# A change to a kernel

A Trainium2 kernel in raw Bass. Each change is traced through the code before it is run; then its result is given, and at the end why.

## The inputs

From the reference program:

~~~python
D_MODEL = 1024
BATCH = 1
SEQ = 256
DEPTH = 1
D_FF = 2816
PLE_DIM = 256
HG_HEADS = 4
HG_KDIM = 128
HG_VDIM = 128
HG_FDIM = HG_HEADS * HG_KDIM
HG_WIDTH = HG_HEADS * HG_VDIM
CHUNK = 64
MLA_HEADS = 4
Q_LORA = 256
KV_LORA = 128
NOPE_DIM = 128
ROPE_DIM = 64
V_DIM = 128
QK_DIM = NOPE_DIM + ROPE_DIM
MLA_WIDTH = MLA_HEADS * V_DIM
QBLOCK = 128
ROPE_THETA = 10000.0
MIX_WIDTH = HG_WIDTH + MLA_WIDTH
IN_SIZES = (HG_FDIM, HG_FDIM, HG_WIDTH, HG_WIDTH, Q_LORA, KV_LORA, ROPE_DIM)
IN_WIDTH = sum(IN_SIZES)
EPS = 1e-6
POOL_GROUPS = 4
POOL_WINDOWS = (2, 4, 8, 16)
POOL_GROUP_W = 128
POOL_W = POOL_GROUPS * POOL_GROUP_W
POOL_OUT_GROUP_W = D_MODEL // POOL_GROUPS
ATTN_HEADS = 16
HEAD_DIM = 64
ATTN_W = ATTN_HEADS * HEAD_DIM
Q_BLOCK = 128
N_BRANCH = 2
IN_W = POOL_W + 3 * ATTN_W + ATTN_HEADS + N_BRANCH * D_MODEL
PEER_HEADS = 8
N_KEYS = 128
N_EXPERTS = N_KEYS * N_KEYS
PEER_HALF = 128
PEER_KEY_DIM = 2 * PEER_HALF
PEER_TOPK = 16
TOK_CHUNK = 128
N_MOD = 6
def setup_inputs(seed=0):
    out = dict(first_inputs(seed))
    for name, value in second_inputs(seed + 1).items():
        if name != "x":
            out[name + "_2"] = value
    return out
def setup_inputs(seed=0):
    import zlib
    import numpy as np
    out = dict(_drawn_inputs(seed))
    spreads = {}
    factors = {'ln_ffn1': 4.16,
     'ln_mix': 2.889,
     'hg_out_norm': 4.942,
     'q_a_norm': 8.0,
     'kv_a_norm': 7.815,
     'ln_ffn2': 5.098,
     'ln_ple': 64.0,
     'norm1_g_2': 4.739,
     'pool_scale_2': 6.008,
     'norm2_g_2': 31.832,
     'final_g_2': 7.905}
    for name, (base, spread) in spreads.items():
        noise = np.random.default_rng([zlib.crc32(name.encode()), seed]).standard_normal(out[name].shape)
        drawn = base * np.exp(spread * noise) if base else spread * noise
        out[name] = __import__('jax').numpy.asarray(drawn.astype(out[name].dtype))
    for name, factor in factors.items():
        out[name] = (out[name] * factor).astype(out[name].dtype)
    return out
~~~

## The kernel

This version passes the check below. Parts that the changes do not touch are left out, as marked.

~~~python
from contextlib import ExitStack
import numpy as np
import concourse.bass as bass
from concourse import mybir
P = 128
T = 256
TB = T // P
D = 1024
C = D // P
FF = 2816
FC = FF // P
FB = FF // T
HH = 4
ROPE = 64
QK = 128 + ROPE
# ... lines 16 to 25 left out
BANKS = 4
# ... lines 27 to 81 left out
    at, out = 0, {}
# ... lines 83 to 93 left out
class Chain:
    def __init__(self, eng, sem, apart):
        self.eng, self.sem, self.waited, self.n, self.turn = eng, sem, apart, 0, 0
    def __call__(self, ins, apart=False):
        self.n += 1
        ins.then_inc(self.sem, 1)
# ... lines 100 to 109 left out
def program(nc, a, out):
    with ExitStack() as ctx:
        sems = {}
        def S(name):
            if name not in sems:
                sems[name] = ctx.enter_context(nc.semaphore(name))
            return sems[name]
        def sb(name, shape, dt=F32):
            return ctx.enter_context(nc.sbuf_tensor(name, shape, dt))
        ps = ctx.enter_context(nc.psum_tensor("ps", [P, 8, 512], F32))
        ring = sb("ring", [P, RAW, SLOT])
        vec = sb("vec", [P, N_VEC])
        con = sb("con", [P, N_CON])
        small = sb("small", [P, N_SMALL])
        keys = sb("keys", [P, 2 * PH, P])
        wf = sb("wf", [P, C, 96])
        lev_mask = sb("lev_mask", [P, LEVELS + 1, P], I32)
        inv_count = sb("inv_count", [P, 4, T])
        h = sb("h", [P, C, T])
        sq = sb("sq", [P, C, T])
        ones = sb("ones", [P, P])
        zeros = sb("zeros", [P, P])
# ... lines 132 to 138 stand in the diff
        lb = sb("lb", [P, 8, HH])
        cos = sb("cos", [ROPE, T])
        sin = sb("sin", [ROPE, T])
        with nc.sbuf_tensor("rows_w", [P, 4, 2 * D], F32) as rows_w:
            pass
        whi = sb("whi", [P, TILES, TILE], F32R)
        wlo = sb("wlo", [P, TILES, TILE], F32R)
        with nc.sbuf_tensor("rows_x", [P, 2, 2 * D], F32) as rows_x:
            pass
        nh = sb("nh", [P, C, T], F32R)
        nl = sb("nl", [P, C, T], F32R)
        with nc.sbuf_tensor("arena", [P, ARENA], F32) as arena:
            pass
        gh = sb("gh", [P, FC, T], F32R)
        gl = sb("gl", [P, FC, T], F32R)
# ... lines 154 to 162 left out
        def V(name, j=0, n=1):
            lo = VEC[name][0] + j
            return vec[:, lo:lo + n]
# ... lines 166 to 168 left out
        ident = K("ident")
# ... lines 170 to 187 left out
        hg, ho = heads(m["g"], HH), heads(m["o"], HH)
        csq, osq, ostd = sq[:, 0:3, :], sq[:, 0:HH, :], sq[:, HH:C, :]
        cq, cqn = heads(m["cq"], 3), heads(m["cqn"], 3)
# ... lines 191 to 199 left out
        ga, gb, o2 = heads(s["ga"], C), heads(s["gb"], C), sq
        at = 0
# ... lines 202 to 318 left out
        def _(pe):
            mm = nc.tensor.matmul
            def bank(n, turn=0):
                if n >= BANKS:
                    pe.wait_ge(S("banks_freed"), turn + (n - BANKS + 1))
# ... lines 324 to 328 left out
            def features(n, turn=0, split_at=None, between=None):
                r = bank(n, turn)
                for t in range(2):
# ... lines 332 to 344 left out
                    if between and t == 0:
                        between()
            def tokens(n):
                r = bank(n)
# ... lines 349 to 353 left out
                for b in range(TB):
                    for k in range(C):
                        cols = slice(b * P, (b + 1) * P)
# ... lines 357 to 361 left out
            def modulation(n, turn=0):
                pe.wait_ge(S("mod_summed"), turn + (n + MOD_RING))
                for j in range(2 * MOD_RING):
                    to = ps[:, 7, 2 * n + j:2 * n + j + 1] if isinstance(turn, int) else \
                        ps[:, 7, bass.ds(turn * 2 + (2 * n + j), 1)]
                    last = mm(to, mod_sum[:, j // 2, (j % 2) * P:(j % 2 + 1) * P], ones[:, 0:1], start=True, stop=True)
                last.then_inc(S("mod_read"), 1)
# ... lines 369 to 381 stand in the diff
                for j in range(1, 4):
                    features(n + j)
                with pe.Fori(1, turns) as i:
                    for j in range(4):
                        features(n + j, i * 4)
                        if j == 1:
                            modulation(mod - MOD_RING, i * 2)
# ... lines 389 to 391 left out
                for j in range(C):
                    r = bank(first + j)
# ... lines 394 to 407 left out
                    if j == 0:
                        modulation(mod + (turns - 1) * MOD_RING)
                    if j == 6:
                        modulation(mod + turns * MOD_RING)
                    if j >= 2:
# ... lines 413 to 424 stand in the diff
                    if extra:
                        extra(j)
# ... lines 427 to 431 left out
                square_sum(m, C - 2)
                square_sum(m, C - 1)
# ... lines 434 to 446 stand in the diff
            def values(n, value, probs):
                pe.wait_ge(S("probs_ready"), n + 1)
                for hd in range(4):
                    nc.tensor.transpose(ps[:, 5, hd * P:(hd + 1) * P], probs[:, hd * P:(hd + 1) * P], ident)
                for b in range(TB):
                    for hd in range(4):
                        at = 512 + hd * T + b * P
                        last = nc.tensor.transpose(ps[:, 6 + b, hd * P:(hd + 1) * P], probs[:, at:at + P], ident)
# ... lines 455 to 458 left out
                for hd in range(4):
                    last = value(hd)
                last.then_inc(S("attended"), 1)
            pe.wait_ge(S("constants"), 2)
            keep_busy(36, bank=5)
# ... lines 464 to 470 stand in the diff
                if n == 0:
                    pe.wait_ge(S("std_ready"), 2)
                else:
                    pe.wait_ge(S("level_read"), n)
                for hd in range(HH):
                    for b in range(TB):
                        at = slice(b * P, (b + 1) * P)
# ... lines 478 to 480 left out
            def latent(n):
                if 2 <= n <= 10:
                    pe.wait_ge(S("latent_copied"), n - 1)
# ... lines 484 to 498 stand in the diff
                        last = mm(to[0:width, j, :], w_q_up[:, k, hd * QK + off:hd * QK + off + width],
                                  cqn[:, k, :], start=(k == 0), stop=(k == 1))
                last.then_inc(S("latent_ready"), 1)
            def k_up(n):
                to = latent(n)
                if n == 5:
                    pe.wait_ge(S("latent_normed"), 2)
                for j in range(2):
                    last = mm(to[:, j, :], w_kv_up[:, (n - 5) * 2 + j, 0:P], cqn[:, 2, :], start=True, stop=True)
                last.then_inc(S("latent_ready"), 1)
            def v_up(n):
                to = latent(n)
                b = n - 7
                mm(to.rearrange("p t n -> p (t n)"), cqn[:, 2, b * P:(b + 1) * P], w_kv_up[:, :, P:2 * P],
                   start=True, stop=True).then_inc(S("latent_ready"), 1)
            def swapped(n):
                to = latent(n)
                j = (n - 9) * 2
                if n == 9:
                    pe.wait_ge(S("latent_copied"), 9)
                if n == 11:
                    pe.wait_ge(S("rotated"), 1)
                width = min(2, HH + 1 - j) * T
                mm(to.rearrange("p t n -> p (t n)")[0:ROPE, 0:width], K("swap", ROPE),
                   xr[0:ROPE, j:j + width // T, :], start=True, stop=True).then_inc(S("latent_ready"), 1)
# ... lines 524 to 529 left out
            features(S_IN + 5)
            level(1, hqf, hk)
            tokens(S_IN + 6)
# ... lines 533 to 538 stand in the diff
            features(S_IN + 8)
            k_up(5)
# ... lines 541 to 549 left out
            keep_busy(4, bank=3)
            level(6, hqf, hk)
            swapped(11)
            keep_busy(8, bank=3)
            level(7, hqf, hk)
            keep_busy(10, bank=3)
            pe.wait_ge(S("level_operands"), LEVELS + 2)
            pe.wait_ge(S("level_read"), LEVELS + 1)
            for hd in range(HH):
# ... lines 559 to 562 left out
            for hd in range(HH):
                to = ps[:, hd // 2, (hd % 2) * T:(hd % 2 + 1) * T]
                cols = slice(hd * P, (hd + 1) * P)
                mm(to[:, 0:P], hv[:, 0, cols], scT[:, hd, 0, :], start=True, stop=True)
                mm(to[:, P:T], hv[:, 1, cols], scT[:, hd, 1, :], start=True, stop=False)
                last = mm(to[:, P:T], hv[:, 0, cols], sc7[:, hd, :], start=False, stop=True)
# ... lines 569 to 577 stand in the diff
                return mm(to, rot[0:ROPE, hd, at], rot[0:ROPE, HH, 0:upto], start=False, stop=True)
            def mla_value(hd):
                to = ps[:, 5 + hd // 2, (hd % 2) * T:(hd % 2 + 1) * T]
                pt = m["prT"]
                cols = slice(hd * P, (hd + 1) * P)
                mm(to[:, 0:P], va[:, 0, cols], pt[:, cols], start=True, stop=True)
# ... lines 584 to 591 stand in the diff
            pe.wait_ge(S("hg_gated"), 1)
            residual(S_OUT, 2, 2)
# ... lines 594 to 605 left out
            def forget():
                pe.wait_ge(S("shifted"), C)
                pe.wait_ge(S("ple_added"), 4)
                for k in range(C):
                    last = mm(ps[0:96, 5, 0:T], wf[:, k, :], sq[:, k, :], start=(k == 0), stop=(k == C - 1))
                last.then_inc(S("forget_ready"), 1)
            for base, step in ((S_IN2, features), (S_IN2 + 4, features), (S_IN2 + 8, tokens)):
                for j in range(4):
                    if base == S_IN2 and j == 0:
                        step(base, split_at=5)
# ... lines 616 to 621 stand in the diff
                    head = 4 * group + hd
                    return mm(to, qp[:, head, b * P:(b + 1) * P], kp[:, head, 0:(b + 1) * P], start=True, stop=True)
                return score
            def fa_value(group):
                def value(hd):
                    head = 4 * group + hd
                    rows = slice((hd % 2) * AD, (hd % 2 + 1) * AD)
                    to = ps[rows, 4, (hd // 2) * T:(hd // 2 + 1) * T]
                    pt, cols = s["prT"], slice(head * AD, (head + 1) * AD)
# ... lines 631 to 634 left out
                return value
            pe.wait_ge(S("decay_rows"), 4)
            pe.wait_ge(S("banks_freed"), S_IN2 + 12)
            slot = S_IN2 + 12
            rest = attention(1, fa_score(0), fa_value(0), s["pr"])
            for group in range(4):
                for j in range(2):
                    features(slot)
                    slot += 1
                pe.wait_ge(S("attended_read"), group + 1)
                keep_busy(12, bank=4)
                rest()
                if group < 3:
                    rest = attention(group + 2, fa_score(group + 1), fa_value(group + 1), s["pr"])
# ... lines 649 to 701 left out
            for b in range(4):
                mm(ps[:, 4 + b, :], zeros[:, :], zeros[:, :].unsqueeze(1).to_broadcast([P, 4, P]), start=True, stop=False,
                   skip_group_check=True)
# ... lines 705 to 710 left out
            def weigh(g):
# ... lines 712 to 717 left out
                mm(ps[:, acc + 1, :], diagonal(g), rows[:, D + 512:2 * D], start=False, stop=False,
                   skip_group_check=True).then_inc(S("weighed"), 1)
# ... lines 720 to 722 left out
        def _(act):
# ... lines 724 to 729 left out
            def square(m, c):
# ... lines 731 to 736 left out
                if m:
                    act.wait_ge(S("sum_ready"), m)
                scale = coef[:, 3 * C + c:3 * C + c + 1] if m == 4 else 1.0
                fn(sq[:, c, :], h[:, c, :], ACT.Square, scale=scale).then_inc(S("squared"), 1)
            def plain_square(c):
# ... lines 742 to 748 stand in the diff
                    act.wait_ge(S("scaled"), k * C + c + 1)
                    fn(nh[:, c, :], sq[:, c, :], ACT.Identity, bias=mod[:, first + c:first + c + 1]
                       ).then_inc(S("high_x"), 1)
                act.wait_ge(S("low_x"), (6 + 2 * k) * C)
                for c in range(C):
                    fn(sq[:, c, :], sq[:, c, :], ACT.Identity, bias=mod[:, first + c:first + c + 1]
                       ).then_inc(S("shifted"), 1)
            def high(tile, turn=0):
                slot = tile // 2
                if tile % 2 == 0:
                    act.wait_ge(S(f"landed{slot % RAW}"), turn * (16 // RAW) + 16 * (slot // RAW + 1))
# ... lines 760 to 762 left out
                fn(whi[:, tile % TILES, :], ring[:, slot % RAW, at:at + TILE], ACT.Copy).then_inc(S("high_w"), 1)
# ... lines 764 to 770 left out
            def high_x(c, x=sq):
# ... lines 772 to 788 left out
            def sines():
                act.wait_ge(S("angle"), 1)
                own(fn(sin[:, :], ang[:, 0, :], ACT.Sin))
                fn(cos[:, :], ang[:, 0, :], ACT.Sin, scale=0.5).then_inc(S("sines"), 1)
            def gate(n, b, before, turn=0):
# ... lines 794 to 796 left out
                fn(silu[:, :, :], pair(n % BANKS), ACT.Silu).then_inc(S("silu_ready"), 1)
# ... lines 798 to 823 left out
            def copied(slot, *ins):
                ins[-1].then_inc(S("banks_freed"), 1)
            act.wait_ge(S("banks_freed"), S_IN)
            for j in range(2):
                product(S_IN + j)
                fn(heads(m["b1"], HH)[:, 2 * j:2 * j + 2, :], pair((S_IN + j) % BANKS), ACT.Sigmoid)
                copied(S_IN + j, fn(hk[:, 2 * j:2 * j + 2, :], pair((S_IN + j) % BANKS), ACT.Sigmoid, scale=-1.0))
            for j in range(2):
                product(S_IN + 2 + j)
                copied(S_IN + 2 + j, fn(hq[:, 2 * j:2 * j + 2, :], pair((S_IN + 2 + j) % BANKS), ACT.Copy))
            product(S_IN + 4)
            copied(S_IN + 4, fn(cq[:, 0:2, :], pair((S_IN + 4) % BANKS), ACT.Copy))
            act.wait_ge(S("banks_freed"), S_IN + 5)
            fn(csq[:, 0:2, :], cq[:, 0:2, :], ACT.Square).then_inc(S("latent_squared"), 1)
            product(S_IN + 5)
            own(fn(cq[:, 2, :], pair((S_IN + 5) % BANKS)[:, 0, :], ACT.Copy))
            copied(S_IN + 5, fn(xr[0:ROPE, HH, :], pair((S_IN + 5) % BANKS)[0:ROPE, 1, :], ACT.Copy))
            fn(csq[:, 2, :], cq[:, 2, :], ACT.Square).then_inc(S("latent_squared"), 1)
            def values_out(j):
                product(S_IN + 6 + j)
                copied(S_IN + 6 + j, fn(hv[:, :, j * T:(j + 1) * T], pair((S_IN + 6 + j) % BANKS), ACT.Copy))
            def latent_out(n, to, rows=P):
                act.wait_ge(S("latent_ready"), n + 1)
                src = ps[0:rows, 6 + n % 2, :]
                fn(to, src if len(to.shape) == 2 else src.rearrange("p (t n) -> p t n", t=2), ACT.Copy
# ... lines 849 to 856 stand in the diff
            latent_out(3, xr[0:ROPE, 0:2, :], ROPE)
            latent_out(4, xr[0:ROPE, 2:4, :], ROPE)
            def out_gate(j):
                product(S_IN + 8 + j)
                copied(S_IN + 8 + j, fn(hg[:, 2 * j:2 * j + 2, :], pair((S_IN + 8 + j) % BANKS), ACT.Silu))
# ... lines 862 to 867 left out
            act.wait_ge(S("hg_out"), 1)
            fn(osq[:, :, :].rearrange("p h t -> p (h t)"), ps[:, 0:2, :].rearrange("p b n -> p (b n)"), ACT.Square
# ... lines 870 to 877 stand in the diff
            def turned_probs(n, prT):
                act.wait_ge(S("probsT_ready"), n + 1)
# ... lines 880 to 882 left out
            exponentials(0, m["pr"])
            turned_probs(0, m["prT"])
            act.wait_ge(S("hg_gated"), 1)
            for c in range(C):
                if c == HH:
# ... lines 888 to 898 left out
            for j in range(4):
# ... lines 900 to 902 left out
                fn(silu[:, :, :], pair((S_PLE + j) % BANKS), ACT.Sigmoid).then_inc(S("ple_gate"), 1)
# ... lines 904 to 909 left out
            square(4, C - 1)
            plain_square(C - 2)
# ... lines 912 to 918 stand in the diff
            for dst, base in ((qp, S_IN2), (kp, S_IN2 + 4)):
                for j in range(4):
                    product(base + j)
                    src = pair((base + j) % BANKS)
                    fn(dst[0:AD, 4 * j:4 * j + 4:2, :], src[0:AD, :, :], ACT.Copy)
                    copied(base + j, fn(dst[AD:P, 4 * j + 1:4 * j + 4:2, :], src[AD:P, :, :], ACT.Copy))
                    if base == S_IN2 and j == 2:
                        act.wait_ge(S("decay_abs"), 1)
                        own(fn(fl[0:96, 1, :], fl[0:96, 1, :], ACT.Exp))
                        fn(fl[0:96, 1, :], fl[0:96, 1, :], ACT.Ln, bias=1.0).then_inc(S("decay_log"), 1)
            for j in range(4):
                product(S_IN2 + 8 + j)
                copied(S_IN2 + 8 + j, fn(v2[:, :, j * T:(j + 1) * T], pair((S_IN2 + 8 + j) % BANKS), ACT.Copy))
            def in2_out(j):
                slot = S_IN2 + 12 + j
                product(slot)
                if j < 2:
                    copied(slot, fn(up[:, 2 * j:2 * j + 2, 16:16 + T], pair(slot % BANKS), ACT.Copy))
                else:
                    to = ga if j < 6 else gb
                    c = (j - 2) % 4 * 2
                    copied(slot, fn(to[:, c:c + 2, :], pair(slot % BANKS), ACT.Sigmoid))
            for group in range(4):
                exponentials(group + 1, s["pr"])
# ... lines 943 to 985 left out
            def activate(j, q, first, size):
# ... lines 987 to 991 left out
                for k in range(first, first + size):
# ... lines 993 to 995 left out
                    fn(diagonal(g), ident, ACT.Copy, scale=u["w"][:, k:k + 1]).then_inc(S("diagonals"), 1)
            def finish(b):
# ... lines 998 to 1006 left out
                fn(lb[:, 6 + b, 0:1], lb[:, 4 + b, 1:2], ACT.Sqrt, bias=lb[:, 6 + b, 2:3], scale=1.0 / D
# ... lines 1008 to 1018 left out
            act.wait_ge(S("inverted"), 1)
            act.wait_ge(S("gained"), 2)
            fn(out_rows[:, 1, 512:D], e["junk"][:, 512:D], ACT.Copy, scale=lb[:, 7, 1:2]).then_inc(S("second_ready"), 1)
            act.wait_ge(S("second_ready"), 1)
            act.dma_start(out[P:T, 512:D], out_rows[:, 1, 512:D]).then_inc(S("stored"), 16)
        @block.vector
        def _(dve):
            v = nc.vector
            own = Chain(dve, S("dve_own"), S("dve_waited"))
            def cols(ap, n):
                return ap.unsqueeze(2).to_broadcast([ap.shape[0], ap.shape[1], n])
            def over(ap, n):
# ... lines 1031 to 1040 stand in the diff
                scaled(m, gain, to, sem)
            tile = 0
            def product(n, turn=0):
# ... lines 1044 to 1049 left out
            def low_x(at, x=sq):
# ... lines 1051 to 1054 left out
            def low_shifted(at, first):
                for c in range(C):
                    dve.wait_ge(S("high_x"), at * C + c + 1)
                    v.scalar_tensor_tensor(nl[:, c, :], sq[:, c, :], mod[:, first + c:first + c + 1],
# ... lines 1059 to 1065 left out
            def angles(part):
                if part == 0:
                    rows = V("lb", 0, 2 * HH).rearrange("p (r h) -> p r h", r=2)
                    own(v.tensor_tensor(lb[:, 4, :], rows[:, 0, :], rows[:, 1, :], ALU.max))
                    v.tensor_tensor(lb[:, 0:2, :], rows, over(lb[:, 4, :], 2), ALU.subtract).then_inc(S("lb_shifted"), 1)
                    dve.wait_ge(S("pos_landed"), 16)
                    dve.wait_ge(S("con_landed"), 16)
                    own(v.tensor_copy(ang[:, 1, :], posi[:, :]))
                    own(v.tensor_scalar(ang[:, 0, :], ang[:, 1, :], K("inv_freq", ROPE), None, ALU.mult))
                    own(v.tensor_scalar(ang[:, 1, :], ang[:, 0, :], TURN_INV, None, ALU.mult))
                    own(v.tensor_scalar(ang[:, 2, :], ang[:, 1, :], ROUND, None, ALU.add))
                else:
                    own(v.tensor_scalar(ang[:, 1, :], ang[:, 2, :], ROUND, None, ALU.subtract))
                    for part in TURN:
                        own(v.scalar_tensor_tensor(ang[:, 0, :], ang[:, 1, :], -part, ang[:, 0, :], ALU.mult, ALU.add))
                    v.tensor_scalar(ang[:, 0, :], ang[:, 0, :], HALF_TURN, -HALF_TURN, ALU.min, ALU.max
                                    ).then_inc(S("angle"), 1)
# ... lines 1083 to 1112 left out
            def swiglu(n, before, mod):
                nonlocal tile
                turns, pairs = FB // 2, mod // 2
                for b in range(2):
                    gated(n + 2 * b, b, before)
                    weighted(mod + b, pairs)
                tile -= 8
                with dve.Fori(1, turns) as i:
                    own.loop(i - 1, 2 * C)
                    for b in range(2):
                        gated(n + 2 * b, i * 2 + b, before, i * 4)
                        weighted(mod + b, i + pairs, i * 2)
# ... lines 1125 to 1127 left out
            def modulated(first):
                dve.wait_ge(S("mod_read"), (first + MODS // 2) // MOD_RING)
                own(v.tensor_tensor(mod[:, 2 * first:2 * first + MODS], ps[:, 7, 2 * first:2 * first + MODS],
                                    V("b_mod", 2 * first, MODS), ALU.add))
            swiglu(S_FFN1, 0, 0)
            def half_residual(slot, mod):
                turns = FB // 2
                for j in range(C):
                    product(slot + j)
                    v.scalar_tensor_tensor(h[:, j, :], ps[:, (slot + j) % BANKS, 0:T], 0.5, h[:, j, :], ALU.mult,
# ... lines 1138 to 1145 stand in the diff
            own(v.tensor_tensor(coef[:, 2 * C:3 * C], V("final1", 0, C), V("final1", 0, C), ALU.mult))
            dve.sem_inc(S("gain_squared"), 1)
            norm(1, V("mix", 0, C), sq, "normed")
            low_x(1)
            modulated(0)
            f = heads(m["b0"], HH)
            raw = heads(m["b1"], HH)
            for hd in range(HH):
# ... lines 1154 to 1162 left out
            def level_read(n):
                dve.wait_ge(S("level_ready"), n + 1)
                v.copy_predicated(m["sc"].rearrange("p (x t) -> p x t", x=2 * HH),
                                  over(lev_mask[:, n, :], 2 * HH),
                                  ps[:, 4:6, :].rearrange("p b n -> p (b n)").rearrange("p (x t) -> p x t", x=2 * HH)
                                  ).then_inc(S("level_read"), 1)
            def widen(n):
                z = 2 ** n
                src, dst = m[f"b{n % 2}"], m[f"b{(n + 1) % 2}"]
                blocks = HH * T // z
# ... lines 1173 to 1179 left out
            level_read(0)
            level_read(1)
# ... lines 1182 to 1197 stand in the diff
                if n >= 5:
                    j = (n - 5) * 2
                    k = min(2, HH + 1 - j)
                    dve.wait_ge(S("latent_ready"), 10 + n - 5)
# ... lines 1202 to 1209 left out
            def softmax(n, pr, st, scale):
                p0 = pr[:, 0:512].rearrange("p (h t) -> p h t", h=4)
                p1 = pr[:, 512:1536].rearrange("p (h t) -> p h t", h=4)
                dve.wait_ge(S("scores_ready"), n + 1)
                if n >= 2:
                    dve.wait_ge(S("probsT_ready"), n)
                v.scalar_tensor_tensor(p0, ps[:, 5, :].rearrange("p (h t) -> p h t", h=4), scale,
                                       over(causal[:, P:2 * P], 4), ALU.mult, ALU.add)
                own(v.scalar_tensor_tensor(p1, ps[:, 6:8, :].rearrange("p b n -> p (b n)").rearrange(
                    "p (h t) -> p h t", h=4), scale, over(causal, 4), ALU.mult, ALU.add))
                v.tensor_reduce(st[:, 0:4], p0, AX, ALU.max)
                own(v.tensor_reduce(st[:, 4:8], p1, AX, ALU.max))
                v.tensor_tensor(p0, p0, cols(st[:, 0:4], P), ALU.subtract)
                own(v.tensor_tensor(p1, p1, cols(st[:, 4:8], T), ALU.subtract))
                dve.sem_inc(S("logits"), 1)
            def normalise(n, pr, st):
                p0 = pr[:, 0:512].rearrange("p (h t) -> p h t", h=4)
                p1 = pr[:, 512:1536].rearrange("p (h t) -> p h t", h=4)
                dve.wait_ge(S("probs_exp"), n + 1)
                v.tensor_reduce(st[:, 8:12], p0, AX, ALU.add)
                own(v.tensor_reduce(st[:, 12:16], p1, AX, ALU.add))
                own(v.reciprocal(st[:, 16:24], st[:, 8:16]))
# ... lines 1232 to 1247 stand in the diff
            dve.wait_ge(S("banks_freed"), S_OUT)
            low_x(2)
            for j in range(4):
                product(S_OUT + j)
                v.tensor_tensor(h[:, 2 * j:2 * j + 2, :], pair((S_OUT + j) % BANKS), h[:, 2 * j:2 * j + 2, :], ALU.add
                                ).then_inc(S("banks_freed"), 1)
            norm(2, V("ffn2", 0, C), sq, "normed")
# ... lines 1255 to 1257 left out
            norm(3, V("ple", 0, C), sq, "normed")
# ... lines 1259 to 1269 left out
            def modulated_norm(m, gain, scale_at, also=None):
                co = coef[:, 0:C]
                own(v.tensor_scalar(coef[:, C:2 * C], mod[:, scale_at:scale_at + C], 1.0, None, ALU.add))
                own(v.tensor_tensor(co, coef[:, C:2 * C], gain, ALU.mult))
                if also is not None:
                    own(v.tensor_tensor(co, co, also, ALU.mult))
                norm(m, co, sq, "scaled")
# ... lines 1277 to 1285 stand in the diff
            own(v.tensor_scalar(fl[0:96, 2, :], fl[0:96, 0, :], -1.0, None, ALU.mult))
            v.tensor_tensor(fl[0:96, 1, :], fl[0:96, 0, :], fl[0:96, 2, :], ALU.min).then_inc(S("decay_abs"), 1)
# ... lines 1288 to 1293 left out
            unscale = float(AD) ** 0.5
# ... lines 1295 to 1297 left out
            for row, odd in ((AD, 0), (0, 1)):
                rs = slice(row, row + 32)
# ... lines 1300 to 1303 left out
            for group in range(4):
                n = group + 1
                softmax(n, s["pr"], s["st"], float(AD) ** -0.5)
                normalise(n, s["pr"], s["st"])
# ... lines 1308 to 1311 left out
            for c in range(C):
# ... lines 1313 to 1315 left out
                ins = v.scalar_tensor_tensor(ga[:, c, :], ps[:, 5 + g % 2, t * T:(t + 1) * T], V("pool_scale", c),
                                             ga[:, c, :], ALU.mult, ALU.mult)
                if t == 1:
                    ins.then_inc(S("pool_read"), 1)
# ... lines 1320 to 1322 left out
            v.tensor_tensor(gb[:, :, :], gb[:, :, :], ga[:, :, :], ALU.add).then_inc(S("branches"), 1)
            low_x(6, gb)
            for j in range(4):
                product(S_OUT2 + j)
                for t in range(2):
                    c = 2 * j + t
                    ins = v.scalar_tensor_tensor(h[:, c, :], pair((S_OUT2 + j) % BANKS)[:, t, :],
                                                 mod[:, 2 * C + c:2 * C + c + 1], h[:, c, :], ALU.mult, ALU.add)
                ins.then_inc(S("banks_freed"), 1)
            modulated_norm(5, V("norm2", 0, C), 4 * C)
            low_shifted(7, 3 * C)
            v.tensor_tensor(gtb, cols(mod[:, 5 * C:6 * C], P),
                            ones[:, :].unsqueeze(1).to_broadcast([P, C, P]), ALU.mult).then_inc(S("gate_columns"), 1)
# ... lines 1336 to 1415 left out
            def scaled_last():
# ... lines 1417 to 1419 left out
                    dve.sem_inc(S("gained"), 1)
                inverse(1)
                dve.sem_inc(S("inverted"), 1)
# ... lines 1423 to 1443 left out
        def _(pool):
# ... lines 1445 to 1449 left out
            g.memset(ones[:, :], 1.0).then_inc(S("constants"), 2)
# ... lines 1451 to 1523 left out
def constants():
    con = np.zeros((P, N_CON), np.float32)
    def put(name, value, rows=P):
# ... lines 1527 to 1544 left out
    at = np.arange(P)
    masks = np.zeros((P, LEVELS + 1, P), np.int32)
    masks[:, 0] = np.eye(P)
    for n in range(LEVELS):
        sb, tb = at[:, None] >> n, at[None, :] >> n
# ... lines 1550 to 1552 left out
def kernel(**inputs):
# ... lines 1554 to 1568 left out
    latent = np.concatenate([w_in[:, 2048:2496], np.zeros((D, 64), np.float32)], 1)
# ... lines 1570 to 1583 left out
    for at in (0, 16, 64, 80):
# ... lines 1585 to 1605 left out
    for name, value in arrays.items():
        value = np.ascontiguousarray(value)
# ... lines 1608 to 1613 left out
~~~

## The check

Each version is built for the chip and then run in the instruction-level simulator with its race detector on. The run must end, and the outputs must be finite and agree with the reference within bounds. A version can fail by a data race, a semaphore race, a deadlock, NaN or inf, wrong values, a read of memory that it has not written, or a refusal by the build. The simulator fills memory that was never written with NaN and refuses most reads of bytes that still belong to an earlier tile.

## Change 1, to the kernel above

~~~diff
--- before.py
+++ after.py
@@ -132,7 +132,7 @@
         pT = sb("pT", [P, 2, T])
         eps = sb("eps", [P, 2])
         std = sb("std", [P, 2, T])
-        rstd = sb("rstd", [P, 2, T])
+        rinv = sb("rinv", [P, 24])
         mod = sb("mod", [P, 6 * C])
         coef = sb("coef", [P, 4 * C])
         silu = sb("silu", [P, 2, T])
@@ -369,13 +369,27 @@
             def keep_busy(n, bank):
                 for _ in range(n):
                     mm(ps[:, bank, 3 * P:4 * P], ones[:, :], ones[:, :], start=True, stop=True, skip_group_check=True)
+            def sums_of_tokens(bank, x, c):
+                if c == 0:
+                    mm(ps[:, bank, 0:TB], zeros[:, :], ones[:, 0:TB], start=True, stop=False, skip_group_check=True)
+                for b in range(TB):
+                    mm(ps[:, bank, b:b + 1], x[:, c, b * P:(b + 1) * P], ones[:, 0:1], start=False, stop=False,
+                       skip_group_check=True)
             def square_sum(m, c):
                 pe.wait_ge(S("squared"), m * C + c + 1)
                 if c == 0 and m:
                     pe.wait_ge(S("std_ready"), m)
-                last = mm(ps[:, 4, 0:T], ones[:, :], sq[:, c, :], start=(c == 0), stop=(c == C - 1))
+                sums_of_tokens(4, sq, c)
                 if c == C - 1:
-                    last.then_inc(S("sum_ready"), 1)
+                    mm(ps[:, 4, 0:TB], zeros[:, :], ones[:, 0:TB], start=False, stop=True, skip_group_check=True
+                       ).then_inc(S("sum_ready"), 1)
+            def spread(m):
+                pe.wait_ge(S("root_inverted"), m + 1)
+                keep_busy(2, bank=6)
+                for b in range(TB):
+                    last = mm(ps[:, 4, T + b * P:T + (b + 1) * P], rinv[:, b:b + 1].to_broadcast([P, P]), ident,
+                              start=True, stop=True, skip_group_check=True)
+                last.then_inc(S("spread"), 1)
             def swiglu(n, mod, blocks_before, m, split_at):
                 turns = FB // 2
                 features(n, split_at=split_at)
@@ -413,12 +427,21 @@
                         square_sum(m, j - 2)
                 square_sum(m, C - 2)
                 square_sum(m, C - 1)
-                keep_busy(15, bank=6)
+                keep_busy(6, bank=6)
+                spread(m)
+                keep_busy(9, bank=6)
             def plain_sum(c):
                 pe.wait_ge(S("plain_squared"), c + 1)
-                last = mm(ps[:, 7, 0:T], ones[:, :], ga[:, c, :], start=(c == 0), stop=(c == C - 1))
+                sums_of_tokens(7, ga, c)
                 if c == C - 1:
-                    last.then_inc(S("plain_summed"), 1)
+                    mm(ps[:, 7, 0:TB], zeros[:, :], ones[:, 0:TB], start=False, stop=True, skip_group_check=True
+                       ).then_inc(S("plain_summed"), 1)
+            def plain_spread():
+                pe.wait_ge(S("plain_inverted"), 1)
+                for b in range(TB):
+                    last = mm(ps[:, 7, T + b * P:T + (b + 1) * P], rinv[:, 2 + b:3 + b].to_broadcast([P, P]), ident,
+                              start=True, stop=True, skip_group_check=True)
+                last.then_inc(S("plain_spread"), 1)
             def residual(slot, split_at, m, extra=None, plain=False):
                 for j in range(4):
                     features(slot + j, split_at=None if j else split_at)
@@ -434,13 +457,17 @@
                 if plain:
                     plain_sum(C - 2)
                     plain_sum(C - 1)
-                keep_busy(15, bank=(slot + 2) % BANKS)
-            def attention(n, score, value, out_banks):
+                keep_busy(6, bank=(slot + 2) % BANKS)
+                spread(m)
+                keep_busy(9, bank=(slot + 2) % BANKS)
+            def attention(n, score, value, out_banks, between=None):
                 if n >= 1:
                     pe.wait_ge(S("probsT_copied"), n)
                 for hd in range(4):
                     score(hd, 0, ps[:, 5, hd * P:(hd + 1) * P])
                 for hd in range(4):
+                    if between and hd in between:
+                        between[hd]()
                     last = score(hd, 1, ps[:, 6 + hd // 2, (hd % 2) * T:(hd % 2 + 1) * T])
                 last.then_inc(S("scores_ready"), 1)
                 return lambda: values(n, value, out_banks)
@@ -464,7 +491,9 @@
             for c in range(C):
                 square_sum(0, c)
             pe.wait_ge(S("con_landed"), 16)
-            keep_busy(12, bank=5)
+            keep_busy(4, bank=5)
+            spread(0)
+            keep_busy(9, bank=5)
             swiglu(S_FFN1, 0, 0, 1, 0)
             def level(n, q, k):
                 pe.wait_ge(S("level_operands"), n + 1)
@@ -484,15 +513,24 @@
                 return ps[:, 6 + n % 2, :].rearrange("p (t n) -> p t n", t=2)
             def latent_sums():
                 pe.wait_ge(S("latent_squared"), 2)
-                to = latent(0)
-                mm(to[:, 0, :], ones[:, :], csq[:, 0, :], start=True, stop=False)
-                mm(to[:, 0, :], ones[:, :], csq[:, 1, :], start=False, stop=True)
-                mm(to[:, 1, :], ones[:, :], csq[:, 2, :], start=True, stop=True).then_inc(S("latent_ready"), 1)
+                to = ps[:, 6, :]
+                for b in range(TB):
+                    at = slice(b * P, (b + 1) * P)
+                    mm(to[:, b:b + 1], csq[:, 0, at], ones[:, 0:1], start=True, stop=False)
+                    mm(to[:, b:b + 1], csq[:, 1, at], ones[:, 0:1], start=False, stop=True)
+                    last = mm(to[:, TB + b:TB + b + 1], csq[:, 2, at], ones[:, 0:1], start=True, stop=True)
+                last.then_inc(S("latent_ready"), 1)
+            def latent_spread():
+                pe.wait_ge(S("latent_inverted"), 1)
+                for b in range(2 * TB):
+                    last = mm(ps[:, 6, b * P:(b + 1) * P], rinv[:, 4 + b:5 + b].to_broadcast([P, P]), ident,
+                              start=True, stop=True)
+                last.then_inc(S("latent_spread"), 1)
             def q_up(n):
                 to = latent(n)
                 width, off = (P, 0) if n < 3 else (ROPE, P)
-                if n == 1:
-                    pe.wait_ge(S("latent_normed"), 1)
+                if n <= 2:
+                    pe.wait_ge(S("latent_normed"), n)
                 for j in range(2):
                     hd = (n - 1) % 2 * 2 + j
                     for k in range(2):
@@ -533,6 +571,7 @@
             latent_sums()
             level(2, hqf, hk)
             tokens(S_IN + 7)
+            latent_spread()
             for n in (1, 2, 3, 4):
                 q_up(n)
             level(3, hqf, hk)
@@ -569,9 +608,17 @@
             last.then_inc(S("hg_out"), 1)
             def hg_sums():
                 pe.wait_ge(S("hg_squared"), 1)
-                for j in range(2):
-                    last = mm(ps[:, 2 + j, :], ones[:, :], osq[:, 2 * j:2 * j + 2, :], start=True, stop=True)
+                for hd in range(HH):
+                    for b in range(TB):
+                        at = TB * hd + b
+                        last = mm(ps[:, 2, at:at + 1], osq[:, hd, b * P:(b + 1) * P], ones[:, 0:1], start=True, stop=True)
                 last.then_inc(S("hg_sums"), 1)
+            def hg_spread():
+                pe.wait_ge(S("hg_inverted"), 1)
+                for at in range(HH * TB):
+                    last = mm(ps[:, 2 + at // 4, at % 4 * P:(at % 4 + 1) * P],
+                              rinv[:, 8 + at:9 + at].to_broadcast([P, P]), ident, start=True, stop=True)
+                last.then_inc(S("hg_spread"), 1)
             def mla_score(hd, b, to):
                 at, upto = slice(b * P, (b + 1) * P), (b + 1) * P
                 mm(to, qn[:, hd, at], kn[:, hd, 0:upto], start=True, stop=False)
@@ -584,8 +631,7 @@
                 mm(to[:, P:T], va[:, 0, cols], pt[:, 512 + hd * P:512 + (hd + 1) * P], start=True, stop=False)
                 return mm(to[:, P:T], va[:, 1, cols], pt[:, 1024 + hd * P:1024 + (hd + 1) * P], start=False, stop=True)
             pe.wait_ge(S("rope_done"), 1)
-            rest = attention(0, mla_score, mla_value, m["pr"])
-            hg_sums()
+            rest = attention(0, mla_score, mla_value, m["pr"], between={0: hg_sums, 2: hg_spread})
             keep_busy(44, bank=4)
             rest()
             pe.wait_ge(S("attended_read"), 1)
@@ -616,6 +662,7 @@
                     else:
                         step(base + j)
                     if base == S_IN2 and j == 1:
+                        plain_spread()
                         forget()
             def fa_score(group):
                 def score(hd, b, to):
@@ -742,7 +789,7 @@
                 fn(ga[:, c, :], h[:, c, :], ACT.Square).then_inc(S("plain_squared"), 1)
             def root(m):
                 act.wait_ge(S("sum_ready"), m + 1)
-                fn(std[:, 0, :], ps[:, 4, 0:T], ACT.Sqrt, bias=eps[:, 1:2] if m == 4 else eps[:, 0:1], scale=1.0 / D
+                fn(std[:, 0, 0:TB], ps[:, 4, 0:TB], ACT.Sqrt, bias=eps[:, 1:2] if m == 4 else eps[:, 0:1], scale=1.0 / D
                    ).then_inc(S("std_ready"), 1)
             def shift(k, first):
                 for c in range(C):
@@ -849,8 +896,9 @@
                    ).then_inc(S("latent_copied"), 1)
             values_out(0)
             act.wait_ge(S("latent_ready"), 1)
-            own(fn(std[:, 0, :], ps[:, 6, 0:T], ACT.Sqrt, bias=eps[:, 0:1], scale=1.0 / (2 * P)))
-            fn(std[:, 1, :], ps[:, 6, T:2 * T], ACT.Sqrt, bias=eps[:, 0:1], scale=1.0 / P).then_inc(S("latent_copied"), 1)
+            own(fn(std[:, 0, 0:TB], ps[:, 6, 0:TB], ACT.Sqrt, bias=eps[:, 0:1], scale=1.0 / (2 * P)))
+            fn(std[:, 0, TB:2 * TB], ps[:, 6, TB:2 * TB], ACT.Sqrt, bias=eps[:, 0:1], scale=1.0 / P
+               ).then_inc(S("latent_copied"), 1)
             values_out(1)
             latent_out(1, qn[:, 0:2, :])
             latent_out(2, qn[:, 2:4, :])
@@ -870,8 +918,8 @@
                ).then_inc(S("hg_squared"), 1)
             fn(m["o"], ps[:, 0:2, :].rearrange("p b n -> p (b n)"), ACT.Copy).then_inc(S("hg_copied"), 1)
             act.wait_ge(S("hg_sums"), 1)
-            fn(ostd[:, :, :].rearrange("p h t -> p (h t)"), ps[:, 2:4, :].rearrange("p b n -> p (b n)"), ACT.Sqrt,
-               bias=eps[:, 0:1], scale=1.0 / P).then_inc(S("hg_std"), 1)
+            fn(std[:, 0, 4:4 + HH * TB], ps[:, 2, 0:HH * TB], ACT.Sqrt, bias=eps[:, 0:1], scale=1.0 / P
+               ).then_inc(S("hg_std"), 1)
             def exponentials(n, pr):
                 act.wait_ge(S("logits"), n + 1)
                 fn(pr, pr, ACT.Exp).then_inc(S("probs_exp"), 1)
@@ -912,7 +960,7 @@
             plain_square(C - 1)
             root(4)
             act.wait_ge(S("plain_summed"), 1)
-            fn(std[:, 1, :], ps[:, 7, 0:T], ACT.Sqrt, bias=eps[:, 0:1], scale=1.0 / D).then_inc(S("plain_std"), 1)
+            fn(std[:, 1, 0:TB], ps[:, 7, 0:TB], ACT.Sqrt, bias=eps[:, 0:1], scale=1.0 / D).then_inc(S("plain_std"), 1)
             shift(0, 0)
             act.wait_ge(S("padded"), 1)
             act.wait_ge(S("banks_freed"), S_IN2)
@@ -1031,10 +1079,11 @@
                 return ap.unsqueeze(1).to_broadcast([ap.shape[0], n, ap.shape[1]])
             def inverse_std(m):
                 dve.wait_ge(S("std_ready"), m + 1)
-                own(v.reciprocal(rstd[:, 0, :], std[:, 0, :]))
+                v.reciprocal(rinv[:, 0:TB], std[:, 0, 0:TB]).then_inc(S("root_inverted"), 1)
             def scaled(m, gain, to, sem):
+                dve.wait_ge(S("spread"), m + 1)
                 for c in range(C):
-                    v.scalar_tensor_tensor(to[:, c, :], h[:, c, :], gain[:, c:c + 1], rstd[:, 0, :], ALU.mult,
+                    v.scalar_tensor_tensor(to[:, c, :], h[:, c, :], gain[:, c:c + 1], ps[:, 4, T:2 * T], ALU.mult,
                                            ALU.mult).then_inc(S(sem), 1)
             def norm(m, gain, to, sem):
                 inverse_std(m)
@@ -1138,8 +1187,8 @@
                                            ALU.add).then_inc(S("banks_freed"), 1)
                     if j < 4:
                         weighted(mod + 2 * turns + j // 2, turns + mod // 2, part=j % 2)
-                    if mod == 0 and j in (3, 4):
-                        angles(j - 3)
+                    if mod == 0 and j in (4, 5):
+                        angles(j - 4)
                     if mod == 0 and j == 6:
                         bounds()
             half_residual(S_DOWN1, 0)
@@ -1182,16 +1231,20 @@
             widen(0)
             def latent_inverse():
                 dve.wait_ge(S("latent_copied"), 1)
-                own(v.reciprocal(rstd[:, :, :].rearrange("p a t -> p (a t)"), std[:, :, :].rearrange("p a t -> p (a t)")))
+                v.reciprocal(rinv[:, 4:4 + 2 * TB], std[:, 0, 0:2 * TB]).then_inc(S("latent_inverted"), 1)
+            def latent_scaled():
+                dve.wait_ge(S("latent_spread"), 1)
                 for k in range(2):
-                    last = v.scalar_tensor_tensor(cqn[:, k, :], cq[:, k, :], V("q_a", k), rstd[:, 0, :], ALU.mult, ALU.mult)
+                    last = v.scalar_tensor_tensor(cqn[:, k, :], cq[:, k, :], V("q_a", k), ps[:, 6, 0:T], ALU.mult, ALU.mult)
                 last.then_inc(S("latent_normed"), 1)
-                v.scalar_tensor_tensor(cqn[:, 2, :], cq[:, 2, :], V("kv_a"), rstd[:, 1, :], ALU.mult, ALU.mult
+                v.scalar_tensor_tensor(cqn[:, 2, :], cq[:, 2, :], V("kv_a"), ps[:, 6, T:2 * T], ALU.mult, ALU.mult
                                        ).then_inc(S("latent_normed"), 1)
             latent_inverse()
             for n in range(2, LEVELS + 1):
                 level_read(n)
                 widen(n - 1)
+                if n == 2:
+                    latent_scaled()
                 if n == 4:
                     dve.wait_ge(S("latent_copied"), 5)
                     v.tensor_tensor(rt[0:ROPE, :, :], xr[0:ROPE, :, :], over(cos[:, :], HH + 1), ALU.mult)
@@ -1232,16 +1285,17 @@
                 v.tensor_tensor(p0, p0, cols(st[:, 16:20], P), ALU.mult)
                 own(v.tensor_tensor(p1, p1, cols(st[:, 20:24], T), ALU.mult))
                 dve.sem_inc(S("probs_ready"), 1)
-            softmax(0, m["pr"], m["st"], float(QK) ** -0.5)
             dve.wait_ge(S("hg_std"), 1)
-            own(v.reciprocal(osq[:, 0:2, :], ostd[:, 0:2, :]))
-            normalise(0, m["pr"], m["st"])
-            own(v.reciprocal(osq[:, 2:HH, :], ostd[:, 2:HH, :]))
+            v.reciprocal(rinv[:, 8:8 + HH * TB], std[:, 0, 4:4 + HH * TB]).then_inc(S("hg_inverted"), 1)
             dve.wait_ge(S("hg_copied"), 1)
+            dve.wait_ge(S("hg_spread"), 1)
             for hd in range(HH):
-                ins = v.scalar_tensor_tensor(ho[:, hd, :], ho[:, hd, :], V("hg_norm", hd), osq[:, hd, :], ALU.mult, ALU.mult)
+                ins = v.scalar_tensor_tensor(ho[:, hd, :], ho[:, hd, :], V("hg_norm", hd),
+                                             ps[:, 2 + hd // 2, hd % 2 * T:(hd % 2 + 1) * T], ALU.mult, ALU.mult)
             own(ins)
             v.tensor_tensor(mixed[:, 0:HH, :], ho[:, :, :], hg[:, :, :], ALU.mult).then_inc(S("hg_gated"), 1)
+            softmax(0, m["pr"], m["st"], float(QK) ** -0.5)
+            normalise(0, m["pr"], m["st"])
             dve.wait_ge(S("attended"), 1)
             v.tensor_copy(mixed[:, HH:C, :].rearrange("p h t -> p (h t)"), ps[:, 5:7, :].rearrange("p b n -> p (b n)")
                           ).then_inc(S("attended_read"), 1)
@@ -1277,9 +1331,10 @@
             modulated_norm(4, V("norm1", 0, C), C, V("final1", 0, C))
             low_shifted(5, 0)
             dve.wait_ge(S("plain_std"), 1)
-            own(v.reciprocal(rstd[:, 1, :], std[:, 1, :]))
+            v.reciprocal(rinv[:, 2:2 + TB], std[:, 1, 0:TB]).then_inc(S("plain_inverted"), 1)
+            dve.wait_ge(S("plain_spread"), 1)
             for c in range(C):
-                ins = v.scalar_tensor_tensor(h[:, c, :], h[:, c, :], V("final1", c), rstd[:, 1, :], ALU.mult, ALU.mult)
+                ins = v.scalar_tensor_tensor(h[:, c, :], h[:, c, :], V("final1", c), ps[:, 7, T:2 * T], ALU.mult, ALU.mult)
             own(ins)
             dve.wait_ge(S("forget_ready"), 1)
             own(v.tensor_scalar(fl[0:96, 0, :], ps[0:96, 5, 0:T], vec[0:96, slice(*VEC["b_f"])], None, ALU.add))
~~~

### Trace

1. The hunks in order:
 - `rstd` [P,2,T] becomes `rinv` [P,24].
 - `sums_of_tokens` puts per-token sums in columns 0:2 of bank 4; `spread` fills bank 4 columns 256:512 (`root_inverted`, `spread`).
 - swiglu and residual tails call `spread(m)`; the plain sum and `plain_spread` use bank 7.
 - `attention` gains `between`; `spread(0)` is added at the start.
 - Latent sums go in bank 6 columns 0:4; `latent_spread` fills bank 6; `q_up` waits change.
 - Hg sums go in bank 2 columns 0:8; `hg_spread` fills banks 2 and 3; both sit inside attention 0.
 - `plain_spread` precedes `forget`.
 - ACT square roots shrink to slices of `std`.
 - DVE reciprocals shrink and the scalings read PSUM.
 - `angles` moves to j = 4, 5; the hg scaling moves ahead of `softmax(0, ...)`.

2. Arithmetic. `mm(ps[:, bank, b:b + 1], x[:, c, b * P:(b + 1) * P], ones[:, 0:1])` contracts the feature partitions, giving one token per output partition. `rinv[:, b:b + 1].to_broadcast([P, P])` against `ident` gives out[i, n] = rinv[n, b] in every row, so columns 256:512 hold the reciprocal for tokens 0 to 255. Scales stay 1/D, 1/(2P) and 1/P. The values are the old ones.

3. Do the accumulation bits survive? At c = 0 the zeros matmul has `start=True` over 0:2, setting both columns' bits; the 16 products use `start=False`, and a zeros matmul with `stop=True` closes. The Trainium skill (PSUM) says a first matmul clears a whole bank's bits, so a `start=True` into bank 4 mid-sum would lose partial sums. Between c = 0 and c = 7 PE runs products in banks 0 to 3, `extra(j)` in banks 5 and 6, modulation in bank 7, and the plain sum in bank 7. None opens bank 4. In `latent_sums` each two-matmul column is finished before the next start. Hg columns are single matmuls. Bits are right.

4. Operands. Each changed `scalar_tensor_tensor` has one PSUM tensor (`ps[:, 4, T:2 * T]`, `ps[:, 6, ...]`, `ps[:, 2 + hd // 2, ...]`, `ps[:, 7, T:2 * T]`) and one SBUF tensor, which the skill permits for VectorE. Each matmul stays within one bank. `hg_spread`, at = 7, writes bank 3 columns 384:512. `rinv` indices are 0:2, 2:4, 4:8, 8:16 of 24. `std` slices are 0:4 and 4:12 of row 0, and 0:2 of row 1.

5. First writers. `ident` is in `con`; `con_landed` is waited before `spread(0)`. `ones` is covered by `pe.wait_ge(S("constants"), 2)`. `zeros` is now read at `square_sum(0, 0)`, where the printed earlier use was late, at `mm(ps[:, 4 + b, :], zeros[:, :]`. Is it written by then? Its memset stands in left-out Pool lines, either before the `ones` memset that increments `constants` or after it. The printed lines do not decide this, so it remains an uncertainty rather than a finding.

6. Norm handshake for m = 0..5. ACT: `sum_ready` m+1, then `std_ready`. DVE: `std_ready` m+1, reciprocal, `root_inverted`. PE: `root_inverted` m+1, `spread`. DVE: `spread` m+1, scaling. PE spreads come from the start (0), FFN1 (1), S_OUT (2), FFN2 and the two later residuals (3, 4, 5), one per `square_sum` series. No engine waits on something queued after its own wait. Rewriting `rinv[:, 0:2]` at m follows spread m-1, already awaited by DVE. Rewriting `std` follows PE's earlier wait on `root_inverted`. Dropping `own` loses no ordering, because DVE's next read waits on `spread`, and `co` is still under `own`.

7. Can PE write bank 4 while `scaled` reads it? After `spread(1)` come S_IN features, needing `low_x(1)`, which is queued after the scaling on DVE; `level(0)` follows them. DVE is a strict FIFO by the skill, and complete products need all eight chunks. `square_sum(m+1, 0)` needs an h made by DVE after scaling m. The `fa_value` values in bank 4 come after S_IN2 products. The accumulation after norm 5 comes after work on its result, though its own waits are left out. The keep-busy writes inside `spread` use bank 6, whose readers (among them `attended_read`, then pool reads ahead of `branches` and `low_x(6, gb)`) precede. This closes as far as printed.

8. Latent path. PE issues sums, `level(2)`, `tokens(S_IN + 7)`, `latent_spread`, `q_up(1)`. DVE runs `latent_inverse` before the loop, then `level_read(2)`, whose level is already queued ahead of `latent_spread`, `widen(1)`, and `latent_scaled`. No cycle. `q_up(2)` overwrites bank 6, which DVE reads in `latent_scaled`: it first waits for `latent_normed` 2, the increment on the last such read. `q_up(1)` uses bank 7 and needs only cqn 0 and 1, increment 1. This hazard was foreseen by `if n <= 2`.

9. Hg path. PE queues first-block scores, `hg_sums`, scores 0 and 1 of block 1, the wait on `hg_inverted`, `hg_spread`, then the rest and `scores_ready`. Were softmax still first on DVE, this would hang; the hunk moves it after `hg_gated`, so DVE reaches `hg_inverted` without scores. ACT reaches `hg_std` before `exponentials(0, ...)`. `hg_spread` overwrites the sums only after ACT read them. Banks 2 and 3 are reused by S_OUT only after `pe.wait_ge(S("hg_gated"), 1)`.

10. `mixed[:, 0:HH, :]` is now written before the scores finish. Does it cover a live operand? `low_x(2)` reads its default `sq` for this product, so `mixed` appears to be `sq`, overlapping `osq`. PE's reads of `osq` precede `hg_sums`, `hg_std` and this write. `ho` was already ACT's destination before attention. No overlap with qn or kn appears.

11. Plain path. DVE waits `plain_spread` after `low_shifted(5, 0)`. PE reaches it after two feature products, whose nh and nl are complete by then, and before `forget`, while DVE waits `forget_ready` only later. Bank 7 columns 256:512 are next written by attention 1, behind `decay_rows`. Ordered.

12. `angles` at j = 4, 5 still precedes `bounds()` at j = 6. DVE's product 5 requires squares up to 3 on PE, and a weight tile that ACT copies only in square 4. ACT's place for `sines` is left out; a hang would need it ahead of square 4.

13. Weighing: no printed line shows a fault. The riskiest new access is `q_up(2)` into bank 6, closed by `latent_normed` 2. The residual doubt is when `zeros` is first set: a late memset would give an unwritten read or a race at the first sum. The forecast is a pass.

Verdict before the run: it passes the check (chance of passing: 77 in 100).

### Result

The version passed the check.

## Why change 1 passed

A near version failed with a data race:

~~~text
RaceCondition: Single-core race (core 0)
WRITE(lb) without proper synchronization with prior op READ(lb) which is Activation instruction #875, but this WRITE is only synchronized with Activation instructions through #874.
Prior Instruction I-9251 : ACT Activation wait:S[gained]>=2 out=[dt.float32@h_set+1536:[[2048, 128], [1, 512]]] in=[dt.float32@arena_set+15872:[[18608, 128], [1, 512]], 0, dt.float32@lb_set+29:[[32, 128], [1, 1]], 0] func=ActivationFunctionType.Copy  update:S[second_ready]++1
Current Instruction I-12437 : DVE Reciprocal wait:S[last_std]>=2 out=[dt.float32@lb_set+29:[[32, 128], [1, 1]]] in=[dt.float32@lb_set+28:[[32, 128], [1, 1]]]  update:S[dve_own]++1
~~~

From that version to this one:

~~~diff
--- before.py
+++ after.py
@@ -385,5 +385,5 @@
                        ).then_inc(S("sum_ready"), 1)
             def spread(m):
-                pe.wait_ge(S("inverted"), m + 1)
+                pe.wait_ge(S("root_inverted"), m + 1)
                 keep_busy(2, bank=6)
                 for b in range(TB):
@@ -1080,5 +1080,5 @@
             def inverse_std(m):
                 dve.wait_ge(S("std_ready"), m + 1)
-                v.reciprocal(rinv[:, 0:TB], std[:, 0, 0:TB]).then_inc(S("inverted"), 1)
+                v.reciprocal(rinv[:, 0:TB], std[:, 0, 0:TB]).then_inc(S("root_inverted"), 1)
             def scaled(m, gain, to, sem):
                 dve.wait_ge(S("spread"), m + 1)
~~~

The easiest place to break this change is the name of the new norm handshake. The kernel's tail already owns a semaphore `inverted`: DVE runs `inverse(1)` and then `dve.sem_inc(S("inverted"), 1)`, while ACT runs `act.wait_ge(S("inverted"), 1)` before copying with `scale=lb[:, 7, 1:2]`.

Here `inverse_std` increments `root_inverted`, and `spread` waits on `root_inverted`. The tail's wait can therefore be met only by the tail's increment.

The near version used `inverted` in both places, so norm 0's reciprocal already met ACT's wait of 1. The message shows the result. ACT I-9251 reads `lb_set+29`, and DVE Reciprocal I-12437 writes that element unordered; 7*4 + 1 = 29 is `lb[:, 7, 1:2]`. The `gained` wait of 2 does not help, because the printed `dve.sem_inc(S("gained"), 1)` stands before `inverse(1)`.

The deciding rule comes from the code and the message: `wait_ge` counts increments whatever their source. Other orderings also hold. The hg scaling runs before `softmax(0, ...)`, so PE's `hg_inverted` wait can be met. `q_up(2)` waits for `latent_normed` 2 before overwriting bank 6.

On a chip. No chip run of this version is shown, and a pass in the simulator leaves that open.

The trace in hindsight. The forecast was right. Steps 6, 8 and 9 carried it: the norm handshake, the bank 6 reuse and the moved softmax all recount as stated. 

The omission is in step 6. It matched `root_inverted` with its wait but did not compare the new semaphore names with the tail's `inverted`, which is where the near version failed. Step 13 likewise ranks `q_up(2)` as the riskiest access.

Step 5 rested on left-out Pool lines; the pass settles for the checker that `zeros` is set before the first sum. Step 10's "`mixed` appears to be `sq`" is a guess, and steps 7 and 12 lean on left-out waits; the pass shows no fault there in the simulator.

To carry over. When a change adds a semaphore handshake in a kernel that makes semaphores by name, search the whole program, tail included, for that name. A reused name lets early increments meet a later `wait_ge` and remove its ordering.
